# Token mixer and squared-ReLU MLP block with split float32 matrix products

A Trainium2 kernel in raw Bass, and a series of changes to it. Each change is traced through the code, then its result is given.

The kernel streams weights through `w_raw` and splits each chunk into a high part, made by ACT in `w_hi`, and a low remainder, made by DVE in `w_lo`, which PE multiplies into the eight PSUM banks. After the mixer, sixteen up-projection blocks are squared and fed to the down projection, where each trip of `for t in range(LEAD, UPS)` uses seven products instead of eight. The combined weight quads for those products are built in `sums` and `w_raw[:, 3, :]`, from a base loaded by SP and additions by accumulating DMAs that Pool issues. Counting semaphores order the engines: `hi_ready`, `lo_ready` and `chunk_used` count weight items, `summed` and `folded` free the PSUM banks, and the DMA counts rise by 16. The per-token factor `inv_rms` is spread over the partitions by PE through bank 0 and copied out by ACT, which counts it on `inv_rms_ready`.

## The inputs

The reference program's inputs, by name, type and shape:

~~~text
x: float32 [1, 256, 2048]
w_in: float32 [1, 2048, 4096]
conv_w: float32 [1, 3, 1024]
pool_w: float32 [1, 4, 256, 256]
pool_scale: float32 [1, 1024]
w_out: float32 [1, 2048, 2048]
norm_mix: float32 [1, 2048]
norm_mlp: float32 [1, 2048]
w_up: float32 [1, 2048, 8192]
w_down: float32 [1, 8192, 2048]
norm_final: float32 [2048]
~~~

## The kernel

This version passes the check below. Parts that the changes do not touch are left out, as marked.

~~~python
import concourse.bass as bass
from concourse import mybir
from contextlib import ExitStack
import numpy as np
D = 2048
S = 256
P = 128
D_CONV = D_POOL = D // 2
WINDOWS = (2, 4, 8, 16)
GROUP = D_POOL // len(WINDOWS)
D_FF = 4 * D
EPS = 1e-6
KT = D // P
NT = 4
BLOCK_COLS = NT * P
CHUNKS = 4
CK = KT // CHUNKS
CHUNK_W = CK * BLOCK_COLS
IN_BLOCKS = (3 * D_CONV + D_POOL) // BLOCK_COLS
OUT_BLOCKS = D // BLOCK_COLS
FIRST_OUT = IN_BLOCKS
FIRST_UP = FIRST_OUT + OUT_BLOCKS
UPS = D_FF // BLOCK_COLS
LEAD = 2
SEVENS = UPS - LEAD
SLICES = UPS // 2
UP_AT = (0, 3, 6, 8)
A11_B11, S5_T1, N3_B22, N6_T2, S7_T3, A12_B21, A22_T4 = 1, 2, 4, 5, 7, 9, 10
STEPS = 11
FIRST_ITEM = CHUNKS * FIRST_UP
FIRST_SEVEN = FIRST_ITEM + CHUNKS * LEAD
FIRST_PLAIN = FIRST_SEVEN + STEPS * SEVENS
PLAINS = 8
PLAIN_OF = ((0, 0, 0), (0, 0, 1), (0, 1, 0), (0, 1, 1), (1, 0, 0), (1, 1, 0), (1, 0, 1), (1, 1, 1))
PLAIN_RAW = (2, 0, 3, 1)
A11, S7, S5, N6, N3, A12, A22, A21 = range(8)
QUADS = 7
FOLDS = 7
POOL_JOBS = 2
HALVES = S // P
IN_CROSSES = IN_BLOCKS + POOL_JOBS
POOL_AFTER = 6
PAD = max(WINDOWS) // 2
EDGE = max(WINDOWS)
G_MIX, G_MLP = 0, KT
CONV_W = 2 * KT
POOL_SCALE = CONV_W + 3 * (KT // 2)
EDGE_INV = POOL_SCALE + KT // 2
IDENT = EDGE_INV + len(WINDOWS) * EDGE
PARAMS = IDENT + P
WARM_UP = 12
def up_item(t, c):
    return FIRST_ITEM + CHUNKS * t + c if t < LEAD else FIRST_SEVEN + STEPS * (t - LEAD) + UP_AT[c]
def term_item(d, term):
    return FIRST_SEVEN + STEPS * d + term
def turn(n):
    return n if isinstance(n, int) and n < POOL_AFTER else n + POOL_JOBS
def build(nc, x_t, x_rows, w_stream, w_quads, pool_w, params, g_final, out):
    F32, F32R = mybir.dt.float32, mybir.dt.float32r
    ALU, ACT = mybir.AluOpType, mybir.ActivationFunctionType
    ctx = ExitStack()
    with ctx:
        def sb(name, shape, dt=F32):
            return ctx.enter_context(nc.sbuf_tensor(name, shape, dt))
        def sem(name):
            return ctx.enter_context(nc.semaphore(name))
# ... lines 67 to 82 left out
        ps = ctx.enter_context(nc.psum_tensor("ps", [P, 2 * NT, 2 * S], F32))
# ... lines 84 to 95 left out
        def junk(t):
            return cross[:, 2 * t:2 * t + 2, :]
        def junk_wide(t):
            return act_b[:, 4 * t:4 * t + 4, :]
# ... lines 100 to 165 left out
        def bank_halves(parity, half):
            return ps[:, NT * parity:NT * parity + NT, half * S:(half + 1) * S]
        def turned_tile(j, i):
            at = S * (i % 2)
            return ps[:, NT * (j % 2) + 2 + i // 2, at:at + S]
        def row_banks(parity):
            return ps[:, NT * parity:NT * parity + HALVES, :]
        def quad_hi_of(g):
            return quads[:, g, :, 0:P]
        def quad_lo_of(g):
            return quads[:, g, :, P:2 * P]
        def quad_count(s, g):
            if s == SLICES - 1:
                return QUADS * s + {A11: 1, A21: 2, A12: 3, A22: 4}[g]
            return QUADS * s + g + 1
        def up_values(t):
            return val if t % 2 else held
        def x_quad(d, t, n):
            at = BLOCK_COLS * (2 * (d % 2) + n)
            return x[:, t, at:at + BLOCK_COLS]
        def plain_raw(f):
            slot = PLAIN_RAW[f % 4]
            return slot, FIRST_UP + LEAD + (SEVENS if slot == 3 else 2 * SEVENS) + f // 4
        def x_cols(j):
            return x[:, :, BLOCK_COLS * j:BLOCK_COLS * (j + 1)]
        def hi(a, k0, k1):
            return a[:, k0:k1, 0:S]
        def lo(a, k0, k1):
            return a[:, k0:k1, S:2 * S]
        def col(c):
            return prm[:, c:c + 1]
        def piece(k):
            return slice(BLOCK_COLS * (k % CK), BLOCK_COLS * (k % CK + 1))
        def is_last(k):
            return k % CK == CK - 1
        block = ctx.enter_context(nc.Block())
        @block.sync
        def _(sp):
            def load_x(k0, k1, loaded):
                sp.dma_start(x_feat[:, k0:k1, :], x_t[:, k0:k1, :]).then_inc(loaded, 16)
            def load_chunk(n, c):
                sp.wait_ge(lo_ready, 4 * n + (c - 3))
                sp.dma_start(w_raw[:, c, :], w_stream[bass.ds(4 * n + c, 1), :, :]
                             .rearrange("a p w -> (a p) w")).then_inc(raw_loaded[c], 16)
            for k in range(KT):
                if k == 0:
# ... lines 212 to 214 left out
                elif k % CK == 0:
                    load_x(k, k + CK, x_loaded[k // CK])
                sp.dma_start(w_raw[:, k // CK, piece(k)], w_stream[k // CK, :, piece(k)])\
                  .then_inc(raw_loaded[k // CK] if is_last(k) else piece_loaded[k], 16)
            load_chunk(1, 0)
            load_chunk(1, 1)
# ... lines 221 to 223 left out
            load_chunk(1, 3)
            with sp.Fori(2, FIRST_UP + LEAD) as n:
                for c in range(CHUNKS):
                    load_chunk(n, c)
            def load_up(t, c, before):
                sp.wait_ge(lo_ready, before + 1)
                sp.dma_start(w_raw[:, c % 2, :], w_stream[CHUNKS * (FIRST_UP + t) + c, :, :])\
                  .then_inc(raw_loaded[c % 2], 16)
            def load_quad(to, d, n, before, loaded):
                sp.wait_ge(lo_ready, before + 1)
                sp.dma_start(to, w_quads[4 * d + n, :, :]).then_inc(loaded, 16)
            sp.wait_ge(value_ready, 2)
            for t in range(LEAD, UPS):
                d = t - LEAD
                lead = d == 0
                load_quad(sums[d % 2], d, 1, up_item(1, 0) if d < 2 else term_item(d - 2, A22_T4),
                          sum_base_loaded[d % 2])
                load_up(t, 0, up_item(1, 0) if lead else up_item(t - 1, 2))
                load_quad(w_raw[:, 3, :], d, 3, up_item(1, 3) if lead else term_item(d - 1, S7_T3),
                          raw_loaded[3])
                load_up(t, 1, up_item(1, 1) if lead else up_item(t - 1, 3))
                load_quad(w_raw[:, 2, :], d, 0, up_item(1, 2) if lead else term_item(d - 1, A12_B21),
                          raw_loaded[2])
                load_up(t, 2, up_item(t, 0))
                load_quad(w_raw[:, 2, :], d, 2, term_item(d, A11_B11), raw_loaded[2])
                load_up(t, 3, up_item(t, 1))
            before = (term_item(SEVENS - 1, A12_B21), up_item(UPS - 1, 2),
                      term_item(SEVENS - 1, S7_T3), up_item(UPS - 1, 3))
            for f in range(PLAINS):
                slot, _ = plain_raw(f)
                d, k, n = PLAIN_OF[f]
                load_quad(w_raw[:, slot, :], SEVENS + d, 2 * k + n,
                          before[f] if f < 4 else FIRST_PLAIN + f - 4, raw_loaded[slot])
            def store(t, j, piece_of_out):
                sp.dma_start(out[:, t, BLOCK_COLS * j:BLOCK_COLS * (j + 1)], piece_of_out)\
                  .then_inc(out_stored, 16)
# ... lines 260 to 262 left out
                sp.wait_ge(out_by_act, 2 * t + 1)
                store(t, 0, x[:, t, 0:BLOCK_COLS])
                sp.wait_ge(out_by_dve, 2 * t + 2)
                store(t, 2, x[:, t, 2 * BLOCK_COLS:3 * BLOCK_COLS])
                sp.wait_ge(out_by_act, 2 * t + 2)
                store(t, 1, x[:, t, BLOCK_COLS:2 * BLOCK_COLS])
            sp.wait_ge(out_stored, 16 * HALVES * OUT_BLOCKS)
        @block.gpsimd
        def _(pool):
            pool.memset(ones[:, :], 1.0).then_inc(consts_set, 1)
            pool.memset(win[:, :, :, 0:PAD], 0.0).then_inc(consts_set, 1)
            pool.wait_ge(x_lo_ready, KT)
            pool.memset(v[:, :, 0:PAD], 0.0).then_inc(v_pads_zero, 1)
            pool.wait_ge(pool_w_ready, 1)
            pool.memset(u[:, :, 0:2], 0.0).then_inc(u_pads_zero, 1)
            def add_quad(to, d, n, after, added):
                pool.wait_ge(lo_ready, after + 1)
                pool.dma_start(to, w_quads[4 * d + n, :, :], accum_op=ALU.add).then_inc(added, 16)
            def add_to_base(d):
                pool.wait_ge(sum_base_loaded[d % 2], 16 * (d // 2 + 1))
                pool.dma_start(sums[d % 2], w_quads[4 * d, :, :], accum_op=ALU.add).then_inc(t1_added, 16)
            add_to_base(0)
            for d in range(SEVENS):
                add_quad(sums[d % 2], d, 3, term_item(d, S5_T1), t2_added)
                add_quad(w_raw[:, 3, :], d, 1, term_item(d, N3_B22), t3_added)
                if d + 1 < SEVENS:
                    add_to_base(d + 1)
                add_quad(sums[d % 2], d, 2, term_item(d, N6_T2), t4_added)
            pool.wait_ge(lo_ready, term_item(SEVENS - 2, A22_T4) + 1)
            pool.dma_start(g_row, g_final[0:1, :].to_broadcast([P, D])).then_inc(g_loaded, 16)
        @block.tensor
        def _(pe):
            def by_hi(bank, weights_hi, act, first):
                return pe.matmul(ps[:, bank, :], weights_hi, act, start=first, stop=False)
            def by_lo(bank, weights_lo, act, last):
                return pe.matmul(ps[:, bank, 0:S], weights_lo, act[:, 0:S], start=False, stop=last)
            def hi_of_chunk(src, c, t):
                for k in range(CK):
                    for nt in range(NT):
                        at = BLOCK_COLS * k + P * nt
                        by_hi(NT * (t % 2) + nt, w_hi[:, c, at:at + P], src[:, CK * c + k, :],
                              c == 0 and k == 0)
            def lo_of_chunk(src, c, t):
                for k in range(CK):
                    for nt in range(NT):
                        at = BLOCK_COLS * k + P * nt
                        mm = by_lo(NT * (t % 2) + nt, w_lo[:, c, at:at + P], src[:, CK * c + k, :],
                                   c == CHUNKS - 1 and k == CK - 1)
                return mm
            def pair(bank, weights_hi, weights_lo, act, first, last):
                if last:
                    pe.matmul(ps[:, bank, 0:S], weights_lo, act[:, 0:S], start=False, stop=False)
                mm = pe.matmul(ps[:, bank, :], weights_hi, act, start=first, stop=last)
                if not last:
                    mm = pe.matmul(ps[:, bank, 0:S], weights_lo, act[:, 0:S], start=False, stop=False)
                return mm
            def products(src, c, k, t, nts=range(NT)):
                kt = CK * c + k
                for nt in nts:
                    at = BLOCK_COLS * k + P * nt
                    mm = pair(NT * (t % 2) + nt, w_hi[:, c, at:at + P], w_lo[:, c, at:at + P],
                              src[:, kt, :], kt == 0, kt == KT - 1)
                return mm
            def gemm_block(n, src, half, acts_before=None, norm=None, norm_after=0,
                           before_pool=False, turn_after=None):
                if not (isinstance(n, int) and n < 2):
                    pe.wait_ge(summed, n - 1 if before_pool else turn(n) - 1)
                for c in range(CHUNKS):
                    if acts_before is not None:
# ... lines 332 to 341 left out
            def spread_norm(r):
                pe.wait_ge(diag_ready, HALVES * (r + 1))
                for t in range(HALVES):
                    mm = pe.matmul(ps[:, 0, P * t:P * (t + 1)], ones[:, :], diag[:, t, :],
                                   start=True, stop=True)
                mm.then_inc(spread, 1)
            def turn_x(j):
                pe.wait_ge(summed, turn(FIRST_OUT + j) + 1)
                if j >= 2:
                    pe.wait_ge(act_ready, 4 + (j - 1))
                for i in range(NT):
                    for t in range(HALVES):
                        at = BLOCK_COLS * j + P * i
                        mm = pe.transpose(turned_tile(j, i)[:, P * t:P * (t + 1)],
                                          x[:, t, at:at + P], prm[:, IDENT:IDENT + P])
                mm.then_inc(turned, 1)
# ... lines 358 to 369 left out
            def row_block(n, parity, acts_before, turn_after=None):
                pe.wait_ge(summed, turn(n) - 1)
                for c in range(CHUNKS):
                    pe.wait_ge(act_ready, acts_before + (c + 1))
                    pe.wait_ge(lo_ready, 4 * n + (c + 1))
                    for k in range(CK):
                        mm = row_products(c, k, parity)
                    mm.then_inc(chunk_used, 1)
                    if turn_after is not None and c == 0:
                        turn_x(turn_after)
# ... lines 380 to 403 left out
            gemm_block(1, act_a, 1, norm=0, norm_after=11)
            pe.wait_ge(inv_rms_ready, 1)
            with pe.Fori(1, POOL_AFTER // 2) as i:
                gemm_block(2 * i, act_a, 0, before_pool=True)
                gemm_block(2 * i + 1, act_a, 1, before_pool=True)
            pe.wait_ge(pool_w_ready, 1)
            for j in range(POOL_JOBS):
# ... lines 411 to 413 left out
            for j in range(OUT_BLOCKS):
                row_block(FIRST_OUT + j, j % 2, 0, turn_after=j - 1 if j else None)
            pe.wait_ge(act_ready, 4 + 3)
            gemm_block(FIRST_UP, act_a, 0, 4, turn_after=3)
            gemm_block(FIRST_UP + 1, act_a, 1, norm=1, norm_after=4)
            pe.wait_ge(inv_rms_ready, 2)
            def up_chunk(t, c):
                g = up_item(t, c)
                if c == 0:
                    pe.wait_ge(summed, turn(FIRST_UP) + (1 if t == LEAD else t))
                pe.wait_ge(hi_ready, g + 1)
                for k in range(CK):
                    for nt in range(NT):
                        at = BLOCK_COLS * k + P * nt
                        by_hi(nt, w_hi[:, g % 4, at:at + P], act_a[:, CK * c + k, :],
                              c == 0 and k == 0)
                pe.wait_ge(lo_ready, g + 1)
                for k in range(CK):
                    for nt in range(NT):
                        at = BLOCK_COLS * k + P * nt
                        mm = by_lo(nt, w_lo[:, g % 4, at:at + P], act_a[:, CK * c + k, :],
                                   c == CHUNKS - 1 and k == CK - 1)
                mm.then_inc(chunk_used, 1)
            def weights_of(of, g, k):
                return of[:, g % 4, BLOCK_COLS * k:BLOCK_COLS * (k + 1)]
            def term(d, which, quad, bank, first):
                g = term_item(d, which)
                pe.wait_ge(quad_ready, quad_count(d // 2, quad))
                pe.wait_ge(hi_ready, g + 1)
                to = ps[:, bank, :]
                for k in range(CK):
                    pe.matmul(to, quads[:, quad, k, 0:P], weights_of(w_hi, g, k),
                              start=first and k == 0, stop=False, skip_group_check=not first)
                    pe.matmul(to, quads[:, quad, k, P:2 * P], weights_of(w_hi, g, k),
                              start=False, stop=False, skip_group_check=not first)
                pe.wait_ge(lo_ready, g + 1)
                for k in range(CK):
                    mm = pe.matmul(to, quads[:, quad, k, 0:P], weights_of(w_lo, g, k),
                                   start=False, stop=k == CK - 1, skip_group_check=not first)
                mm.then_inc(chunk_used, 1)
            for t in range(LEAD, UPS):
                d = t - LEAD
                up_chunk(t, 0)
                if d == 0:
                    pe.wait_ge(summed, turn(FIRST_UP) + LEAD)
                else:
                    pe.wait_ge(folded, FOLDS * d)
                term(d, A11_B11, A11, NT, True)
                term(d, S5_T1, S5, NT + 1, True)
                up_chunk(t, 1)
                pe.wait_ge(folded, FOLDS * d + 2)
                term(d, N3_B22, N3, NT + 1, False)
                term(d, N6_T2, N6, NT, False)
                up_chunk(t, 2)
                pe.wait_ge(folded, FOLDS * d + 4)
                term(d, S7_T3, S7, NT, False)
                up_chunk(t, 3)
                term(d, A12_B21, A12, NT + 2, True)
                pe.wait_ge(folded, FOLDS * d + 5)
                term(d, A22_T4, A22, NT, False)
            def plain(f, halves, done):
                g = FIRST_PLAIN + f
                d, k2, n = PLAIN_OF[f]
                bank = (6, 4, 0, 2)[2 * d + n]
                of_half = ((A11, A21), (A12, A22))[k2]
                pe.wait_ge(hi_ready, g + 1)
                pe.wait_ge(lo_ready, g + 1)
                for k in range(CK):
                    for i, (at, of) in enumerate(((0, w_hi), (P, w_hi), (0, w_lo))):
                        for t in halves:
                            mm = pe.matmul(ps[:, bank + t, :], quads[:, of_half[t], k, at:at + P],
                                           weights_of(of, g, k), start=k2 == 0 and k == 0 and i == 0,
                                           stop=k2 == 1 and k == CK - 1 and i == 2)
                if done:
                    mm.then_inc(chunk_used, 1)
                return mm
            last_slice = SLICES - 1
            pe.wait_ge(quad_ready, quad_count(last_slice, A21))
            pe.wait_ge(folded, FOLDS * SEVENS - 1)
            plain(0, range(HALVES), True)
            pe.wait_ge(folded, FOLDS * SEVENS)
            plain(1, range(HALVES), True)
            pe.wait_ge(quad_ready, quad_count(last_slice, A22))
            plain(2, range(HALVES), True)
            plain(3, range(HALVES), True)
            pe.wait_ge(summed, turn(FIRST_UP) + UPS)
            plain(4, range(HALVES), True)
            plain(5, range(HALVES), True)
            for t in range(HALVES):
                plain(6, (t,), False)
                plain(7, (t,), False).then_inc(half_done, 1)
        @block.scalar
        def _(act):
            act.dma_start(prm[:, :], params[:, :]).then_inc(params_loaded, 16)
            def split(n, c):
                act.wait_ge(raw_loaded[c], 16 * n + 16)
                if not (isinstance(n, int) and n == 0):
                    act.wait_ge(chunk_used, 4 * n + (c - 3))
                act.activation(w_hi[:, c, :], w_raw[:, c, :], ACT.Copy).then_inc(hi_ready, 1)
            def take_cross(t, parity):
                if not (isinstance(t, int) and t == 0):
                    act.wait_ge(summed, t)
                act.activation(cross[:, :, :], bank_halves(parity, 1), ACT.Copy).then_inc(cross_ready, 1)
            def take_block(n, parity):
                act.wait_ge(chunk_used, 4 * n + 4)
                take_cross(turn(n), parity)
            def section(n, before_last=None, parity=1):
                for c in range(CHUNKS - 1):
                    split(n, c)
                if before_last:
                    take_block(n - 1, parity)
                    before_last()
                split(n, CHUNKS - 1)
            def nothing():
                pass
            def act_b_hi(values, k0):
                def go():
                    act.wait_ge(value_ready, values)
                    act.activation(hi(act_b, k0, k0 + NT), val[:, :, :], ACT.Copy)\
                       .then_inc(act_hi_ready, 1)
                return go
            def square_half(t, j, count):
                act.wait_ge(ssq_ready, count - HALVES)
                act.activation(junk(t), x[:, t, BLOCK_COLS * j:BLOCK_COLS * (j + 1)],
                               ACT.Square, accum_out=ssq[:, t, j:j + 1]).then_inc(ssq_ready, 1)
            def square_rows(j, before):
                for t in range(HALVES):
                    square_half(t, j, before + t + 1)
            def root(r, t0, t1):
                act.wait_ge(mean_ready, r + 1)
                act.activation(tok_root[:, t0:t1], tok_mean[:, t0:t1], ACT.Sqrt)\
                   .then_inc(root_ready, 1)
            def take_spread(r):
                act.wait_ge(spread, r + 1)
                act.activation(inv_rms[:, :], ps[:, 0, 0:S], ACT.Copy).then_inc(inv_rms_ready, 1)
            act.wait_ge(params_loaded, 16)
            for k in range(KT):
# ... lines 551 to 554 left out
                act.activation(act_a[:, k, 0:S], x_feat[:, k, :], ACT.Copy, scale=col(G_MIX + k))\
                   .then_inc(x_hi_ready, 1)
                act.wait_ge(raw_loaded[k // CK] if is_last(k) else piece_loaded[k], 16)
                act.activation(w_hi[:, k // CK, piece(k)], w_raw[:, k // CK, piece(k)], ACT.Copy)\
                   .then_inc(hi_ready if is_last(k) else piece_hi, 1)
            act.wait_ge(x_lo_ready, KT)
            act.dma_start(pool_raw, pool_w[:, :]).then_inc(pool_w_loaded, 16)
# ... lines 562 to 570 left out
            def diff(g):
                act.wait_ge(diff_ready, g + 1)
                act.activation(hi(act_b, 2 * g, 2 * g + 2), win[:, g % 2, :, PAD:PAD + S], ACT.Copy)\
                   .then_inc(diff_hi, 1)
# ... lines 575 to 623 left out
            def hi_of(g, raw):
                act.wait_ge(chunk_used, g - 3)
                act.activation(w_hi[:, g % 4, :], raw, ACT.Copy).then_inc(hi_ready, 1)
            def up_hi(t, c):
                loads = FIRST_UP + LEAD + 2 * (t - LEAD) + c // 2 + 1
                act.wait_ge(raw_loaded[c % 2], 16 * loads)
                hi_of(up_item(t, c), w_raw[:, c % 2, :])
            def take_up(t):
                act.wait_ge(chunk_used, up_item(t, CHUNKS - 1) + 1)
                if t >= 3:
                    act.wait_ge(quad_ready, quad_count((t - 3) // 2, N3))
                act.wait_ge(summed, turn(FIRST_UP) + t)
                banks = bank_halves(1 if t == 1 else 0, 1)
                act.activation(cross[:, :, :], banks, ACT.Copy).then_inc(cross_ready, 1)
            def square_up(t):
                act.wait_ge(value_ready, 2 + t + 1)
                to = up_values(t)
                act.activation(to[:, :, :], to[:, :, :], ACT.Square).then_inc(squared, 1)
            def quad_hi(s, g, src, last_term):
                if s:
                    act.wait_ge(chunk_used, term_item(2 * s - 1, last_term) + 1)
                act.activation(quad_hi_of(g), src, ACT.Copy).then_inc(quad_hi_ready, 1)
            for c in range(CHUNKS):
                split(FIRST_UP + 1, c)
            take_up(0)
            take_spread(1)
            square_up(0)
            act.wait_ge(squared, 1)
            quad_hi(0, A11, held[:, :, 0:P], None)
            act.wait_ge(part_ready, 1)
            quad_hi(0, S7, part_2, None)
            parts = 1
            for t in range(LEAD, UPS):
                d, s = t - LEAD, (t - LEAD) // 2
                folding = d % 2 == 0
                up_hi(t, 0)
                take_up(t - 1)
                act.wait_ge(raw_loaded[2], 16 * (FIRST_UP + LEAD + 2 * d + 1))
                hi_of(term_item(d, A11_B11), w_raw[:, 2, :])
                square_up(t - 1)
                act.wait_ge(t1_added, 16 * (d + 1))
                hi_of(term_item(d, S5_T1), sums[d % 2])
                if folding:
                    act.wait_ge(part_ready, parts + 1)
                    quad_hi(s, S5, part_0, S5_T1)
                up_hi(t, 1)
                if folding:
                    act.wait_ge(part_ready, parts + 2)
                    quad_hi(s, N6, part_1, N6_T2)
                act.wait_ge(raw_loaded[3], 16 * (FIRST_UP + LEAD + d + 1))
                hi_of(term_item(d, N3_B22), w_raw[:, 3, :])
                if folding:
                    act.wait_ge(part_ready, parts + 3)
                    quad_hi(s, N3, part_0, N3_B22)
                    parts += 3
                act.wait_ge(t2_added, 16 * (d + 1))
                hi_of(term_item(d, N6_T2), sums[d % 2])
                if folding:
                    act.wait_ge(squared, t)
                    quad_hi(s, A12, val[:, :, 0:P], A12_B21)
                    quad_hi(s, A22, val[:, :, P:S], A22_T4)
                else:
                    act.wait_ge(squared, t)
                    quad_hi(s + 1, A11, held[:, :, 0:P], A11_B11)
                up_hi(t, 2)
                act.wait_ge(t3_added, 16 * (d + 1))
                hi_of(term_item(d, S7_T3), w_raw[:, 3, :])
                up_hi(t, 3)
                act.wait_ge(raw_loaded[2], 16 * (FIRST_UP + LEAD + 2 * d + 2))
                hi_of(term_item(d, A12_B21), w_raw[:, 2, :])
                act.wait_ge(t4_added, 16 * (d + 1))
                hi_of(term_item(d, A22_T4), sums[d % 2])
                if not folding and s + 1 < SLICES - 1:
                    act.wait_ge(part_ready, parts + 1)
                    quad_hi(s + 1, S7, part_2, S7_T3)
                    parts += 1
                elif not folding:
                    quad_hi(s + 1, A21, held[:, :, P:S], A22_T4)
            def plain_hi(f):
                slot, loads = plain_raw(f)
                act.wait_ge(raw_loaded[slot], 16 * (loads + 1))
                hi_of(FIRST_PLAIN + f, w_raw[:, slot, :])
            plain_hi(0)
# ... lines 707 to 726 left out
        def _(dve):
            def split(n, c):
                dve.wait_ge(hi_ready, 4 * n + (c + 1))
                dve.tensor_tensor(out=w_lo[:, c, :], in0=w_raw[:, c, :],
                                  in1=w_hi[:, c, :].bitcast(F32), op=ALU.subtract)\
                   .then_inc(lo_ready, 1)
            def add_halves(t, parity, crosses):
                dve.wait_ge(cross_ready, crosses)
                dve.tensor_tensor(out=val[:, :, :], in0=bank_halves(parity, 0),
                                  in1=cross[:, :, :], op=ALU.add).then_inc(summed, 1)
                dve.wait_ge(summed, t + 1)
            def section(n, before_last, parity, crosses):
                for c in range(CHUNKS - 1):
                    split(n, c)
                add_halves(turn(n - 1), parity, crosses)
                before_last()
                split(n, CHUNKS - 1)
            def add_rows(n, parity, j):
                dve.wait_ge(chunk_used, 4 * n + 4)
                dve.tensor_tensor(out=x_cols(j), in0=row_banks(parity), in1=x_cols(j), op=ALU.add)\
                   .then_inc(summed, 1)
                dve.wait_ge(summed, turn(n) + 1)
            def row_section(n, parity, j):
                for c in range(CHUNKS - 1):
                    split(n, c)
                add_rows(n - 1, parity, j)
                split(n, CHUNKS - 1)
            def by_token():
                return inv_rms[:, None, :].to_broadcast([P, NT, S])
            def times_inv_rms(count, to):
                dve.tensor_tensor(out=to, in0=val[:, :, :], in1=by_token(), op=ALU.mult)\
                   .then_inc(normed, 1)
                dve.wait_ge(normed, count)
            def lo_of_val(count, k0):
                dve.wait_ge(act_hi_ready, count)
                dve.tensor_tensor(out=lo(act_b, k0, k0 + NT), in0=val[:, :, :],
                                  in1=hi(act_b, k0, k0 + NT).bitcast(F32), op=ALU.subtract)\
                   .then_inc(act_ready, 1)
                dve.wait_ge(act_ready, count)
            def lo_of_scaled(to, src, c):
                return dve.scalar_tensor_tensor(out=to[:, S:2 * S], in0=src, scalar=col(c),
                                                in1=to[:, 0:S].bitcast(F32),
                                                op0=ALU.mult, op1=ALU.subtract)
            def sum_squares(r, t0, t1, first, count):
                dve.wait_ge(ssq_ready, count)
                dve.tensor_reduce(out=tok_sum[:, t0:t1], in_=ssq[:, t0:t1, 0:OUT_BLOCKS],
                                  axis=mybir.AxisListType.X, op=ALU.add).then_inc(ssq_summed, 1)
                dve.wait_ge(ssq_summed, first)
            def token_rms(r, t0, t1, sums):
                mean, inv, tmp = tok_mean[:, t0:t1], tok_inv[:, t0:t1], tok_tmp[:, t0:t1]
                def step(i, op):
                    op.then_inc(newton, 1)
                    dve.wait_ge(newton, 4 * r + i + 1)
# ... lines 780 to 789 left out
            def spread_rms(r):
                token_rms(r, 0, HALVES, ssq[:, :, 0] if r == 0 else tok_sum)
                for t in range(HALVES):
                    dve.tensor_scalar(diag[:, t, :], prm[:, IDENT:IDENT + P], r_tok[:, t:t + 1], None,
                                      op0=ALU.mult).then_inc(diag_ready, 1)
            for k in range(KT):
# ... lines 796 to 801 left out
                dve.tensor_tensor(out=w_lo[:, k // CK, piece(k)], in0=w_raw[:, k // CK, piece(k)],
                                  in1=w_hi[:, k // CK, piece(k)].bitcast(F32), op=ALU.subtract)\
                   .then_inc(lo_ready if is_last(k) else piece_lo, 1)
            for c in range(CHUNKS):
                split(1, c)
# ... lines 807 to 809 left out
            def window(op):
                op.then_inc(window_step, 1)
                steps[0] += 1
                dve.wait_ge(window_step, steps[0])
# ... lines 814 to 835 left out
            def diff_lo(g):
                d = win[:, g % 2, :, :]
                dve.wait_ge(diff_hi, g + 1)
                dve.tensor_tensor(out=lo(act_b, 2 * g, 2 * g + 2), in0=d[:, :, PAD:PAD + S],
                                  in1=hi(act_b, 2 * g, 2 * g + 2).bitcast(F32), op=ALU.subtract)\
                   .then_inc(diff_act, 1)
                dve.wait_ge(diff_act, g + 1)
            def take_v(j):
                times_inv_rms(j + 1, v[:, NT * j:NT * j + NT, PAD:PAD + S])
            add_halves(0, 0, 1)
            split(2, 0)
            dve.wait_ge(consts_set, 2)
            dve.wait_ge(inv_rms_ready, 1)
            dve.wait_ge(pool_hi_ready, 1)
            dve.tensor_tensor(out=pool_lo, in0=pool_raw.rearrange("p (g w) -> p g w", g=4),
# ... lines 851 to 867 left out
            def c_block(j):
                def go():
                    if j == 0:
                        dve.wait_ge(u_pads_zero, 1)
                    uj = u[:, NT * j:NT * j + NT, 2:2 + S]
                    times_inv_rms(3 + 2 * j, uj)
                    dve.tensor_tensor(out=uj, in0=uj, in1=by_token(), op=ALU.mult)\
                       .then_inc(normed, 1)
                return go
            def take_xt(j):
                uj = u[:, NT * j:NT * j + NT, 2:2 + S]
                dve.tensor_tensor(out=uj, in0=uj, in1=val[:, :, :], op=ALU.mult).then_inc(gated, 1)
                dve.wait_ge(gated, j + 1)
# ... lines 881 to 893 left out
            def xt_block(j):
                def go():
                    take_xt(j)
                    convolve(j)
                return go
            def b_block(j):
                def go():
                    times_inv_rms(7 + j, val[:, :, :])
                    dve.tensor_tensor(out=val[:, :, :], in0=val[:, :, :],
                                      in1=conv[:, NT * j:NT * j + NT, PAD:PAD + S], op=ALU.mult)\
                       .then_inc(value_ready, 1)
                    dve.wait_ge(value_ready, j + 1)
                    lo_of_val(3 + j, 8 + NT * j)
                return go
# ... lines 908 to 935 left out
                dve.wait_ge(act_hi_ready, 4 + j + 1)
                for i in range(NT):
                    op = lo_of_scaled(act_a[:, NT * j + i, :], turned_tile(j, i), G_MLP + NT * j + i)
                op.then_inc(act_ready, 1)
            sum_squares(1, 0, HALVES, 1, HALVES * (1 + OUT_BLOCKS))
            spread_rms(1)
            def lo_of(g, raw):
                dve.wait_ge(hi_ready, g + 1)
                dve.tensor_tensor(out=w_lo[:, g % 4, :], in0=raw, in1=w_hi[:, g % 4, :].bitcast(F32),
                                  op=ALU.subtract).then_inc(lo_ready, 1)
            def up_lo(t, c):
                lo_of(up_item(t, c), w_raw[:, c % 2, :])
            def add_up(t):
                to = up_values(t)
                dve.wait_ge(cross_ready, IN_CROSSES + t + 1)
                dve.tensor_tensor(out=to[:, :, :], in0=bank_halves(1 if t == 1 else 0, 0),
                                  in1=cross[:, :, :], op=ALU.add).then_inc(summed, 1)
                dve.wait_ge(summed, turn(FIRST_UP) + t + 1)
                dve.wait_ge(inv_rms_ready, 2)
                dve.scalar_tensor_tensor(out=to[:, :, :], in0=to[:, :, :], scalar=0.0, in1=by_token(),
                                         op0=ALU.max, op1=ALU.mult).then_inc(value_ready, 1)
            def quad_lo(s, g, src):
                dve.wait_ge(quad_hi_ready, quad_count(s, g))
                dve.tensor_tensor(out=quad_lo_of(g), in0=src, in1=quad_hi_of(g).bitcast(F32),
                                  op=ALU.subtract).then_inc(quad_ready, 1)
                dve.wait_ge(quad_ready, quad_count(s, g))
            def fold(d, i, term, bank, t, n, op):
                dve.wait_ge(chunk_used, term_item(d, term) + 1)
                if FOLDS * d + i > 1:
                    dve.wait_ge(folded, FOLDS * d + i - 1)
                to = x_quad(d, t, n)
                dve.tensor_tensor(out=to, in0=to, in1=ps[:, bank, :], op=op).then_inc(folded, 1)
            parts = [0]
            def made(op):
                op.then_inc(part_ready, 1)
                parts[0] += 1
                dve.wait_ge(part_ready, parts[0])
            def make_s7():
                made(dve.tensor_tensor(out=part_2, in0=held[:, :, 0:P], in1=held[:, :, P:S],
                                       op=ALU.subtract))
            for c in range(CHUNKS):
                split(FIRST_UP + 1, c)
            add_up(0)
            dve.wait_ge(squared, 1)
            make_s7()
            quad_lo(0, A11, held[:, :, 0:P])
            for t in range(LEAD, UPS):
                d, s = t - LEAD, (t - LEAD) // 2
                folding = d % 2 == 0
                if d:
                    fold(d - 1, 5, S7_T3, NT, 1, 1, ALU.subtract)
                if folding:
                    quad_lo(s, S7, part_2)
                up_lo(t, 0)
                add_up(t - 1)
                lo_of(term_item(d, A11_B11), w_raw[:, 2, :])
                dve.wait_ge(squared, t)
                if folding:
                    made(dve.tensor_tensor(out=part_0, in0=val[:, :, P:S], in1=held[:, :, P:S],
                                           op=ALU.subtract))
                if d:
                    fold(d - 1, 6, A12_B21, NT + 2, 0, 0, ALU.add)
                lo_of(term_item(d, S5_T1), sums[d % 2])
                if folding:
                    quad_lo(s, S5, part_0)
                    made(dve.scalar_tensor_tensor(out=part_1, in0=held[:, :, 0:P], scalar=-1.0,
                                                  in1=part_0, op0=ALU.mult, op1=ALU.subtract))
                if d:
                    fold(d - 1, 7, A22_T4, NT, 1, 0, ALU.add)
                up_lo(t, 1)
                if folding:
                    quad_lo(s, N6, part_1)
                    made(dve.scalar_tensor_tensor(out=part_0, in0=part_1, scalar=-1.0,
                                                  in1=val[:, :, 0:P], op0=ALU.mult, op1=ALU.subtract))
                elif s + 1 < SLICES - 1:
                    make_s7()
                lo_of(term_item(d, N3_B22), w_raw[:, 3, :])
                if folding:
                    quad_lo(s, N3, part_0)
                fold(d, 1, A11_B11, NT, 0, 0, ALU.add)
                lo_of(term_item(d, N6_T2), sums[d % 2])
                if folding:
                    quad_lo(s, A12, val[:, :, 0:P])
                    quad_lo(s, A22, val[:, :, P:S])
                else:
                    quad_lo(s + 1, A11, held[:, :, 0:P])
                fold(d, 2, S5_T1, NT + 1, 1, 1, ALU.subtract)
                up_lo(t, 2)
                lo_of(term_item(d, S7_T3), w_raw[:, 3, :])
                fold(d, 3, N3_B22, NT + 1, 0, 1, ALU.subtract)
                up_lo(t, 3)
                fold(d, 4, N6_T2, NT, 0, 1, ALU.subtract)
                lo_of(term_item(d, A12_B21), w_raw[:, 2, :])
                lo_of(term_item(d, A22_T4), sums[d % 2])
            def plain_lo(f):
                lo_of(FIRST_PLAIN + f, w_raw[:, plain_raw(f)[0], :])
            def add_rows_of(j, f, bank):
                dve.wait_ge(chunk_used, FIRST_PLAIN + f + 1)
                dve.tensor_tensor(out=x_cols(j), in0=ps[:, bank:bank + HALVES, :], in1=x_cols(j),
                                  op=ALU.add).then_inc(rows_added, 1)
            last_slice = SLICES - 1
            fold(SEVENS - 1, 5, S7_T3, NT, 1, 1, ALU.subtract)
            quad_lo(last_slice, A21, held[:, :, P:S])
            plain_lo(0)
# ... lines 1040 to 1049 left out
            plain_lo(5)
            dve.wait_ge(folded, FOLDS * SEVENS)
            add_rows_of(0, 2, 6)
            plain_lo(6)
# ... lines 1054 to 1079 left out
def blocks_of(w, order):
    w = w.reshape(CHUNKS, CK, P, -1, BLOCK_COLS)[:, :, :, order]
    return w.transpose(3, 0, 2, 1, 4).reshape(len(order) * CHUNKS, P, CHUNK_W)
def kernel(x, w_in, conv_w, pool_w, pool_scale, w_out, norm_mix, norm_mlp, w_up, w_down, norm_final):
# ... lines 1084 to 1088 left out
    def tiles(a):
        return a.reshape(-1, P).T
# ... lines 1091 to 1111 left out
    ins = [nc.dram_tensor(name, a.shape, F32, kind="ExternalInput").ap() for name, a in arrays.items()]
    out = nc.dram_tensor("out", (P, HALVES, D), F32, kind="ExternalOutput").ap()
# ... lines 1114 to 1118 left out
~~~

## The check

Each version is built for the chip and then run in the instruction-level simulator with its race detector on. The run must end, and the outputs must be finite and agree with the reference within bounds. A version can fail by a data race (a PSUM bank conflict among them), a semaphore race, a deadlock, NaN or inf, wrong values, a read of memory that it has not written, or a refusal by the build. The simulator fills memory that was never written with NaN and refuses most reads of bytes that still belong to an earlier tile.

## Change 1, to the kernel above

~~~diff
--- before.py
+++ after.py
@@ -184,8 +184,9 @@
             at = BLOCK_COLS * (2 * (d % 2) + n)
             return x[:, t, at:at + BLOCK_COLS]
         def plain_raw(f):
-            slot = PLAIN_RAW[f % 4]
-            return slot, FIRST_UP + LEAD + (SEVENS if slot == 3 else 2 * SEVENS) + f // 4
+            return PLAIN_RAW[f % 4], {2: CHUNKS * 0 + FIRST_UP + LEAD + 2 * SEVENS,
+                                      3: FIRST_UP + LEAD + SEVENS}.get(
+                                          PLAIN_RAW[f % 4], FIRST_UP + LEAD + 2 * SEVENS) + f // 4
         def x_cols(j):
             return x[:, :, BLOCK_COLS * j:BLOCK_COLS * (j + 1)]
         def hi(a, k0, k1):
@@ -278,15 +279,9 @@
             def add_quad(to, d, n, after, added):
                 pool.wait_ge(lo_ready, after + 1)
                 pool.dma_start(to, w_quads[4 * d + n, :, :], accum_op=ALU.add).then_inc(added, 16)
-            def add_to_base(d):
-                pool.wait_ge(sum_base_loaded[d % 2], 16 * (d // 2 + 1))
-                pool.dma_start(sums[d % 2], w_quads[4 * d, :, :], accum_op=ALU.add).then_inc(t1_added, 16)
-            add_to_base(0)
             for d in range(SEVENS):
                 add_quad(sums[d % 2], d, 3, term_item(d, S5_T1), t2_added)
                 add_quad(w_raw[:, 3, :], d, 1, term_item(d, N3_B22), t3_added)
-                if d + 1 < SEVENS:
-                    add_to_base(d + 1)
                 add_quad(sums[d % 2], d, 2, term_item(d, N6_T2), t4_added)
             pool.wait_ge(lo_ready, term_item(SEVENS - 2, A22_T4) + 1)
             pool.dma_start(g_row, g_final[0:1, :].to_broadcast([P, D])).then_inc(g_loaded, 16)
@@ -443,13 +438,13 @@
                 to = ps[:, bank, :]
                 for k in range(CK):
                     pe.matmul(to, quads[:, quad, k, 0:P], weights_of(w_hi, g, k),
-                              start=first and k == 0, stop=False, skip_group_check=not first)
+                              start=first and k == 0, stop=False)
                     pe.matmul(to, quads[:, quad, k, P:2 * P], weights_of(w_hi, g, k),
-                              start=False, stop=False, skip_group_check=not first)
+                              start=False, stop=False)
                 pe.wait_ge(lo_ready, g + 1)
                 for k in range(CK):
                     mm = pe.matmul(to, quads[:, quad, k, 0:P], weights_of(w_lo, g, k),
-                                   start=False, stop=k == CK - 1, skip_group_check=not first)
+                                   start=False, stop=k == CK - 1)
                 mm.then_inc(chunk_used, 1)
             for t in range(LEAD, UPS):
                 d = t - LEAD
@@ -661,7 +656,7 @@
                 act.wait_ge(raw_loaded[2], 16 * (FIRST_UP + LEAD + 2 * d + 1))
                 hi_of(term_item(d, A11_B11), w_raw[:, 2, :])
                 square_up(t - 1)
-                act.wait_ge(t1_added, 16 * (d + 1))
+                act.wait_ge(t1_added, d + 1)
                 hi_of(term_item(d, S5_T1), sums[d % 2])
                 if folding:
                     act.wait_ge(part_ready, parts + 1)
@@ -951,7 +946,6 @@
                 dve.tensor_tensor(out=to[:, :, :], in0=bank_halves(1 if t == 1 else 0, 0),
                                   in1=cross[:, :, :], op=ALU.add).then_inc(summed, 1)
                 dve.wait_ge(summed, turn(FIRST_UP) + t + 1)
-                dve.wait_ge(inv_rms_ready, 2)
                 dve.scalar_tensor_tensor(out=to[:, :, :], in0=to[:, :, :], scalar=0.0, in1=by_token(),
                                          op0=ALU.max, op1=ALU.mult).then_inc(value_ready, 1)
             def quad_lo(s, g, src):
@@ -975,6 +969,7 @@
                                        op=ALU.subtract))
             for c in range(CHUNKS):
                 split(FIRST_UP + 1, c)
+            dve.wait_ge(inv_rms_ready, 2)
             add_up(0)
             dve.wait_ge(squared, 1)
             make_s7()
@@ -988,6 +983,10 @@
                     quad_lo(s, S7, part_2)
                 up_lo(t, 0)
                 add_up(t - 1)
+                dve.wait_ge(raw_loaded[2], 16 * (FIRST_UP + LEAD + 2 * d + 1))
+                dve.wait_ge(sum_base_loaded[d % 2], 16 * (d // 2 + 1))
+                dve.tensor_tensor(out=sums[d % 2], in0=sums[d % 2], in1=w_raw[:, 2, :], op=ALU.add)\
+                   .then_inc(t1_added, 1)
                 lo_of(term_item(d, A11_B11), w_raw[:, 2, :])
                 dve.wait_ge(squared, t)
                 if folding:
@@ -995,6 +994,7 @@
                                            op=ALU.subtract))
                 if d:
                     fold(d - 1, 6, A12_B21, NT + 2, 0, 0, ALU.add)
+                dve.wait_ge(t1_added, d + 1)
                 lo_of(term_item(d, S5_T1), sums[d % 2])
                 if folding:
                     quad_lo(s, S5, part_0)
~~~

The sum of two quads in `sums` moves from a Pool accumulating DMA to a DVE add counted on `t1_added`, `term` drops `skip_group_check`, the `inv_rms_ready` wait moves ahead of `add_up(0)`, and `plain_raw` is rewritten. Two things are to be checked: whether `inv_rms_ready` can reach 2 before `add_up(0)` increments `summed`, and whether every `start=False` matmul in `term` meets an accumulation group that admits it.

`take_spread(1)` on ACT makes the second increment of `inv_rms_ready`, and it waits for `spread` at 2. PE gives that in `spread_norm(1)`, whose matmuls write `ps[:, 0, P * t:P * (t + 1)]`, columns 0 to 255 of bank 0. Those columns hold block `FIRST_UP`, which `add_up(0)` reads through `bank_halves(1 if t == 1 else 0, 0)`. To overwrite them without a race PE has to hold `spread_norm(1)` until `summed` goes from 14 to 15, the first sign that the read is done.

With the wait moved, DVE stops ahead of `add_up(0)` with `inv_rms_ready` at 1. ACT stops with `spread` at 1, PE with `summed` at 14, and the fifteenth increment lies behind DVE's wait. The circle is closed.

In `term`, `S5_T1` stops its group in bank `NT + 1`, and `N3_B22` continues there with `start=False`, now without its exemption from the group check. PE issues its first `term` after `gemm_block(FIRST_UP + 1, act_a, 1, norm=1, norm_after=4)`, where it is stuck, so the deadlock comes first.

Verdict: it deadlocks.

Result: the version deadlocked.

~~~text
DeadlockException: Deadlock detected!
simulate(): machine quiescent with 9 timeline(s) still parked — deadlock:
  Core 0: DVE waits for ACT, ACT waits for PE, PE waits for DVE.
  The program has branches, so an instruction said to be still to come may never run.
  Core 0: DVE is stuck at I-7286 (EventSemaphore, just before kernel.py:946): inv_rms_ready (Sem149) is 1 and must be >= 2. ACT I-6140 (Activation, kernel.py:543) would add 1, but ACT is stuck at it.
  Core 0: ACT is stuck at I-6140 (Activation, kernel.py:543): spread (Sem148) is 1 and must be >= 2. PE I-2070 (Matmult, kernel.py:340) would add 1, but comes 2 instructions after I-2068, where PE is stuck.
[cut]
~~~

## Change 2, to the kernel above

~~~diff
--- before.py
+++ after.py
@@ -278,15 +278,9 @@
             def add_quad(to, d, n, after, added):
                 pool.wait_ge(lo_ready, after + 1)
                 pool.dma_start(to, w_quads[4 * d + n, :, :], accum_op=ALU.add).then_inc(added, 16)
-            def add_to_base(d):
-                pool.wait_ge(sum_base_loaded[d % 2], 16 * (d // 2 + 1))
-                pool.dma_start(sums[d % 2], w_quads[4 * d, :, :], accum_op=ALU.add).then_inc(t1_added, 16)
-            add_to_base(0)
             for d in range(SEVENS):
                 add_quad(sums[d % 2], d, 3, term_item(d, S5_T1), t2_added)
                 add_quad(w_raw[:, 3, :], d, 1, term_item(d, N3_B22), t3_added)
-                if d + 1 < SEVENS:
-                    add_to_base(d + 1)
                 add_quad(sums[d % 2], d, 2, term_item(d, N6_T2), t4_added)
             pool.wait_ge(lo_ready, term_item(SEVENS - 2, A22_T4) + 1)
             pool.dma_start(g_row, g_final[0:1, :].to_broadcast([P, D])).then_inc(g_loaded, 16)
@@ -661,7 +655,7 @@
                 act.wait_ge(raw_loaded[2], 16 * (FIRST_UP + LEAD + 2 * d + 1))
                 hi_of(term_item(d, A11_B11), w_raw[:, 2, :])
                 square_up(t - 1)
-                act.wait_ge(t1_added, 16 * (d + 1))
+                act.wait_ge(t1_added, d + 1)
                 hi_of(term_item(d, S5_T1), sums[d % 2])
                 if folding:
                     act.wait_ge(part_ready, parts + 1)
@@ -988,6 +982,10 @@
                     quad_lo(s, S7, part_2)
                 up_lo(t, 0)
                 add_up(t - 1)
+                dve.wait_ge(raw_loaded[2], 16 * (FIRST_UP + LEAD + 2 * d + 1))
+                dve.wait_ge(sum_base_loaded[d % 2], 16 * (d // 2 + 1))
+                dve.tensor_tensor(out=sums[d % 2], in0=sums[d % 2], in1=w_raw[:, 2, :], op=ALU.add)\
+                   .then_inc(t1_added, 1)
                 lo_of(term_item(d, A11_B11), w_raw[:, 2, :])
                 dve.wait_ge(squared, t)
                 if folding:
@@ -995,6 +993,7 @@
                                            op=ALU.subtract))
                 if d:
                     fold(d - 1, 6, A12_B21, NT + 2, 0, 0, ALU.add)
+                dve.wait_ge(t1_added, d + 1)
                 lo_of(term_item(d, S5_T1), sums[d % 2])
                 if folding:
                     quad_lo(s, S5, part_0)
~~~

The addition of quad 0 into `sums[d % 2]` moves from a Pool accumulating DMA to a DVE `tensor_tensor` that reads `w_raw[:, 2, :]`, and `t1_added` now counts by one. Two things are to be checked: whether `w_raw[:, 2, :]` and `sums[d % 2]` hold the quads of `d` throughout the add, and whether `t1_added` orders the add before `hi_of` and `lo_of` read `sums[d % 2]`.

SP brings quad 0 of `d` into slot 2, and DVE waits for `raw_loaded[2]` at `16 * (FIRST_UP + LEAD + 2 * d + 1)`, 240 for `d == 0`, the count at which ACT reads the same quad. The next load into that slot waits for `lo_ready` at `term_item(d, A11_B11) + 1`, given by the `lo_of` behind the add; VectorE's queue is strict FIFO by the Trainium skill's PSUM page. `sums[d % 2]` receives quad 1 once per `d`, awaited as `16 * (d // 2 + 1)`, and Pool's next write there waits for the `lo_of` of `S5_T1`. Both operands hold still. Inside SP's loop those loads, and the loads ahead of them, wait only for `lo_ready` items that DVE gives before this add, so DVE's new waits can be met.

With `add_to_base` gone, the add alone raises `t1_added`, by 1 per `d`, on the instruction itself. A count of `d + 1` therefore means that the add for `d` is complete. ACT waits for it before `hi_of` and DVE before `lo_of`, so both read the full sum of quads 0 and 1.

Verdict: it passes the check.

Result: the version passed the check.

## Change 3, to the kernel above

~~~diff
--- before.py
+++ after.py
@@ -995,6 +995,7 @@
                                            op=ALU.subtract))
                 if d:
                     fold(d - 1, 6, A12_B21, NT + 2, 0, 0, ALU.add)
+                dve.wait_ge(t1_added, d + 1)
                 lo_of(term_item(d, S5_T1), sums[d % 2])
                 if folding:
                     quad_lo(s, S5, part_0)
~~~

DVE gains a wait for `d + 1` on `t1_added` before `lo_of` reads `sums[d % 2]`, while `add_to_base` still increments that semaphore by 16. Two things are to be checked: whether the full accumulation into `sums[d % 2]` is ordered before that `lo_of` by its `hi_ready` wait, and whether the new wait can always be met without work that DVE does after it.

The accumulating DMA of `add_to_base` raises `t1_added` by 16. ACT waits for `16 * (d + 1)` before its `hi_of` for `S5_T1`, which raises `hi_ready` to `g + 1`, 59 for `d == 0`. DVE's `lo_of` opens with `dve.wait_ge(hi_ready, g + 1)`. The whole DMA is thus ordered before DVE's read, through ACT.

The new wait asks for 1 at `d == 0`. `add_to_base(0)` stands ahead of Pool's loop and waits itself for `sum_base_loaded[0]` at 16, whose load waits for `lo_ready` at 53, so no later DVE work is involved. For `d >= 1` the earlier DMAs alone give `16 * d`, which is at least `d + 1`. The wait never blocks for good.

It does, however, accept a part of a DMA. By the Trainium skill's DMA page sixteen engines each post 1, and only the full 16 means that the data has landed. The count of 1 is reached with fifteen posts outstanding, which is a semaphore race at this wait. A chip would not be harmed, because the `hi_ready` wait in `lo_of` still covers the whole DMA.

Verdict: it fails with a semaphore race.

Result: the version failed with a semaphore race.

~~~text
SemaphoreRace: DVE (I-7340) waits for semaphore $153 t1_added >= 1, which can be met part-way through Pool (I-395) (incremented it to 16): on hardware the wait may pass before all of it has landed.
~~~

## Change 4, to the kernel above

~~~diff
--- before.py
+++ after.py
@@ -661,7 +661,7 @@
                 act.wait_ge(raw_loaded[2], 16 * (FIRST_UP + LEAD + 2 * d + 1))
                 hi_of(term_item(d, A11_B11), w_raw[:, 2, :])
                 square_up(t - 1)
-                act.wait_ge(t1_added, 16 * (d + 1))
+                act.wait_ge(t1_added, d + 1)
                 hi_of(term_item(d, S5_T1), sums[d % 2])
                 if folding:
                     act.wait_ge(part_ready, parts + 1)
~~~

ACT's wait on `t1_added` before the `S5_T1` call of `hi_of` goes from `16 * (d + 1)` to `d + 1`, while `add_to_base` still adds 16 per DMA. Two things are to be checked: whether the new count is reached only after the accumulation for `d` has landed in `sums[d % 2]`, and whether DVE's `lo_of`, ordered by `hi_ready`, reads the finished sum.

`add_to_base(0)` is a DMA on Pool's queue, and its 16 on `t1_added` arrive as sixteen single posts, one per DMA engine, each after that engine's own share has landed. ACT now waits for 1 at `d == 0`. The first post satisfies it while fifteen shares of `sums[0]` can still hold quad 1 alone. The wait can therefore pass inside the DMA's own increments, which is a semaphore race at ACT's wait.

The count is too low in the next trip too. At `d == 1` the wait asks for 2, and the 16 from `add_to_base(0)` already exceed it, so this wait does not hold ACT for `add_to_base(1)`. The wait for `d == 0` comes earlier on ACT and is met first.

DVE's `lo_of` waits for `hi_ready` at `g + 1`, 59 for `d == 0`, and that increment comes from the very `hi_of` that passed too early. At `d == 0` no other line puts the accumulation ahead of DVE's read. `w_hi` and `w_lo` can both be made from an unfinished sum.

Verdict: it fails with a semaphore race.

Result: the version failed with a semaphore race.

~~~text
SemaphoreRace: Activation (I-6187) waits for semaphore $153 t1_added >= 1, which can be met part-way through Pool (I-395) (incremented it to 16): on hardware the wait may pass before all of it has landed.
~~~

## Change 5, on top of change 2

~~~diff
--- before.py
+++ after.py
@@ -993,7 +993,6 @@
                                            op=ALU.subtract))
                 if d:
                     fold(d - 1, 6, A12_B21, NT + 2, 0, 0, ALU.add)
-                dve.wait_ge(t1_added, d + 1)
                 lo_of(term_item(d, S5_T1), sums[d % 2])
                 if folding:
                     quad_lo(s, S5, part_0)
~~~

DVE no longer waits for `d + 1` on `t1_added` between its own add into `sums[d % 2]` and the `S5_T1` call of `lo_of`. Two things are to be checked: whether ACT's wait on `t1_added` is met only after the add for `d` has completed, and whether the `hi_ready` wait in `lo_of` carries that order back to DVE's read of `sums[d % 2]`.

In the version it starts from, one line raises `t1_added`: DVE's `dve.tensor_tensor(out=sums[d % 2], ...)` with `.then_inc(t1_added, 1)`, once per `d`. The update belongs to the engine instruction and fires on its completion, so `d + 1` is reached only when the add for `d` has written `sums[d % 2]`. ACT's `act.wait_ge(t1_added, d + 1)` stands directly before its `hi_of` for `S5_T1`. The first place holds.

`lo_of` opens with `dve.wait_ge(hi_ready, g + 1)`. For `d == 0`, `g` is `term_item(0, S5_T1)`, 58, so DVE waits for 59. ACT counts one per item in order: 56 after block `FIRST_UP + 1`, 57 for `up_hi(t, 0)`, 58 for `A11_B11` and 59 for `S5_T1`; each later `d` adds 11. The awaited increment is that of the `hi_of` which waited for `t1_added`.

The order runs from the add through `t1_added` to ACT and through `hi_ready` back to DVE. Pool's next write to `sums[d % 2]` waits for `lo_ready` from this `lo_of`, so DVE reads the finished sum.

Verdict: it passes the check.

Result: the version passed the check.
